# A change to a kernel

A Trainium2 kernel in raw Bass. Each change is traced through the code before it is run; then its result is given, and at the end why.

## The inputs

From the reference program:

~~~python
D_MODEL = 1024
BATCH = 1
SEQ = 256
DEPTH = 2
GRID_W = 64
CTX_LEN = 256
NORM_EPS = 1e-6
N_MOD = 6
HEAD_DIM = 64
N_Q_HEADS = 8
N_KV_HEADS = 2
GROUP = N_Q_HEADS // N_KV_HEADS
ATTN_W = N_Q_HEADS * HEAD_DIM
KV_W = N_KV_HEADS * HEAD_DIM
Q_BLOCK = 128
ROPE_THETA = 10000.0
HYENA_W = D_MODEL // 4
HYENA_SHORT = 3
HYENA_BANDS = 16
HYENA_EMB = 1 + 2 * HYENA_BANDS
HYENA_FFN = 64
HYENA_FAST_DECAY = 0.3
HYENA_SLOW_DECAY = 1.5
HYENA_TARGET = 1e-2
CONF_W = D_MODEL // 4
CONF_K = 31
N_BRANCH = 3
K_OFF = ATTN_W
HY_OFF = K_OFF + 2 * KV_W
CF_OFF = HY_OFF + 3 * HYENA_W
G_OFF = CF_OFF + 2 * CONF_W
IN_W = G_OFF + N_BRANCH * D_MODEL
N_EXPERTS = 16
N_GROUPS = 4
TOPK_GROUPS = 1
TOP_K = 2
EXPERT_FF = D_MODEL // 2
kernel_name = "hybrid_gated_attn_hyena_conformer_moe"
F32 = jnp.float32
~~~

The reference program's inputs, by name, type and shape:

~~~text
x: float32 [1, 256, 1024]
c: float32 [1, 1024]
ctx: float32 [1, 256, 1024]
c_ctx: float32 [1024]
w_mod: float32 [2, 1024, 6144]
b_mod: float32 [2, 6144]
g_norm1: float32 [2, 1024]
g_norm2: float32 [2, 1024]
w_in: float32 [2, 1024, 5120]
q_norm: float32 [2, 64]
k_norm: float32 [2, 64]
hy_short_w: float32 [2, 3, 768]
hy_short_b: float32 [2, 768]
hy_w1: float32 [2, 33, 64]
hy_b1: float32 [2, 64]
hy_w2: float32 [2, 64, 64]
hy_b2: float32 [2, 64]
hy_w3: float32 [2, 64, 512]
hy_freq: float32 [2, 64]
hy_bias: float32 [2, 256]
cf_dw_w: float32 [2, 31, 256]
cf_dw_b: float32 [2, 256]
cf_ln_g: float32 [2, 256]
cf_ln_b: float32 [2, 256]
p_attn: float32 [2, 512, 1024]
p_hyena: float32 [2, 256, 1024]
p_conv: float32 [2, 256, 1024]
w_out: float32 [2, 1024, 1024]
w_router: float32 [1024, 16]
b_router: float32 [16]
w_exp_gate: float32 [2, 16, 1024, 512]
w_exp_up: float32 [2, 16, 1024, 512]
w_exp_down: float32 [2, 16, 512, 1024]
~~~

## The kernel

This version passes the check below. Parts that the changes do not touch are left out, as marked.

~~~python
import math
from contextlib import ExitStack
import numpy as np
import concourse.bass as bass
from concourse import mybir
def shape_constants(seq, hyena_w):
    f = np.float32
    half, quarter = 32, 16
    t = np.arange(seq)
    inv = 10000.0 ** (-np.arange(0, half, 2) / half)
    row, col = (t // 64)[:, None] * inv, (t % 64)[:, None] * inv
    ang = np.concatenate([row, row, col, col], axis=-1).T
    cos, sin = np.cos(ang), np.sin(ang)
    rot = np.zeros((64, 64))
    for b in range(2):
        for i in range(quarter):
            rot[b * half + i, b * half + quarter + i] = -1.0
            rot[b * half + quarter + i, b * half + i] = 1.0
    rot2 = np.kron(np.eye(2), rot)
    theta = 2.0 * np.pi * (np.arange(seq) + 0.5) / (2 * seq)
    cc, ss = np.cos(np.outer(t, theta)), np.sin(np.outer(t, theta))
    tl = np.linspace(0.0, 1.0, seq)[:, None]
# ... lines 23 to 26 left out
    deltas = np.tile(np.linspace(lo, hi, hyena_w), 2)
# ... lines 28 to 42 left out
def hybrid_backbone(nc, A, out):
    f32, f32r, i32 = mybir.dt.float32, mybir.dt.float32r, mybir.dt.int32
    ALU, ACT, AX = mybir.AluOpType, mybir.ActivationFunctionType, mybir.AxisListType
    MUL, ADD, SUB = ALU.mult, ALU.add, ALU.subtract
    P = 128
    SEQ, D = A["x"].shape[1], A["x"].shape[2]
    DEPTH, NE, FF = A["w_mod"].shape[0], A["w_exp_gate"].shape[1], A["w_exp_gate"].shape[3]
    KT = D // P
    TOK = 2 * SEQ
    EPS = 1e-6
    UW = 256
    UE = KT * UW
    RING = 3
    BIG = 1.0e30
    NI = NE + (2 * TOK - 1) // P
    TWO_PI_HI, TWO_PI_LO, ROUND = 6.28125, 2 * math.pi - 6.28125, 1.5 * 2.0 ** 23
    PI = 3.1415925
    LAYER_SEMS = (
# ... lines 61 to 77 left out
    FIRST_GATE = len(units)
# ... lines 79 to 82 left out
    NU = len(units)
    at = {u: n for n, u in enumerate(units)}
    n_tiles = {"mod": 1, "in": 2, "gate": 2, "proj_h": 8, "proj_a": 4, "proj_c": 8, "out": 2}
# ... lines 86 to 103 left out
    def unit_view(buf, n):
        k = {"proj_h": 2, "proj_c": 2, "proj_a": 4}.get(units[n][0], KT)
        return buf[:, :].rearrange("p (k n) -> p k n", k=k)
    HEAD0 = FIRST_GATE - 1
    NH = 8
    H_SLOT = at["mod", 8]
    Q_SLOT, K_SLOT, KROT_SLOT = at["mod", 17], at["mod", 18], at["in", 4]
    U_SLOT, Y_SLOT = at["mod", 21], at["in", 7]
    ctx = ExitStack()
    with ctx:
        base = [-(-nc.sbuf_base // 64) * 64]
        LIMIT = nc.sbuf_usable_end
        def at_byte(name, shape, dt, off):
            size = 4 * int(np.prod(shape[1:]))
            assert off + size <= LIMIT, (name, off + size - LIMIT)
            return nc.alloc_sbuf_tensor_at(name, shape, dt, offset=off)
        def keep(name, shape, dt=f32):
            off = base[0]
            base[0] += -(-4 * int(np.prod(shape[1:])) // 32) * 32
            return at_byte(name, shape, dt, off)
        def region(kib):
            off = base[0]
            base[0] += int(kib * 1024)
            assert base[0] <= LIMIT, (base[0] - LIMIT)
            return off
# ... lines 129 to 132 left out
        headmean, before = keep("headmean", [P, P]), keep("before", [P, P])
        iota, rot = keep("iota", [P, P]), keep("rot", [P, P])
        headsum, fold, first = keep("headsum", [P, 2]), keep("fold", [4, 2]), keep("first", [P, 36])
# ... lines 136 to 146 left out
        CONV = region(4)
# ... lines 148 to 151 left out
        K = 1024
# ... lines 153 to 178 left out
        H = at_byte("H", [P, 2, 2, SEQ], f32, R9)
        zraw = at_byte("zraw", [P, 4, TOK], f32, R3)
        zsq = at_byte("zsq", [P, 4, TOK], f32, R3 + 8 * K)
# ... lines 182 to 194 left out
        Y = at_byte("Y", [P, 2, 2, TOK], f32, R6)
# ... lines 196 to 226 left out
        HU, EW, EP = UE // 2, 12, 6
        stage_b = at_byte("stage_b", [P, 4 * HU], f32, R3)
        stage_c = at_byte("stage_c", [P, 2 * HU], f32, R5 + 4 * K)
        def half_unit(bufs, s):
            return bufs[s // 2][:, (s % 2) * HU:(s % 2 + 1) * HU]
        def estage(j):
            if j < 6:
                return half_unit(stage, j)
            return stage_b[:, (j - 6) * HU:(j - 5) * HU] if j < 10 else stage_c[:, (j - 10) * HU:(j - 9) * HU]
# ... lines 236 to 239 left out
        bank = [ctx.enter_context(nc.psum_tensor(f"bank{i}", [P, 512], f32)) for i in range(8)]
        x_spill = nc.dram_tensor("x_spill", (P, KT * TOK), f32, kind="Internal").ap()
        y_rows = nc.dram_tensor("y_rows", ((NI + 1) * P, D), f32, kind="Internal").ap()
        def row_bank(b):
            return bank[b % 7]
        sems = {name: ctx.enter_context(nc.semaphore(name)) for name in LAYER_SEMS}
        numbers = sorted(x.num for x in sems.values())
        assert numbers == list(range(numbers[0], numbers[0] + len(numbers)))
        def sem(l, name):
            if name in LAYER_SEMS:
                return sems[name]
            if (l, name) not in sems:
                sems[l, name] = ctx.enter_context(nc.semaphore(f"{name}_{l}"))
            return sems[l, name]
        class Program:
            def __init__(self, eng, name):
                self.eng, self.steps, self.count = eng, sem("all", name), 0
            def step(self, ins):
                self.count += 1
                ins.then_inc(self.steps, 1)
            def sync(self):
                self.eng.wait_ge(self.steps, self.count)
            def then(self, ins):
                self.step(ins)
                self.sync()
        block = ctx.enter_context(nc.Block())
        def span(l):
            return TOK if l < DEPTH - 1 else SEQ
        def seqs(l):
            return span(l) // SEQ
        def small_loads(eng, l):
            def load(l, name, dst, src):
                eng.dma_start(dst, src).then_inc(sem(l, name), 16)
# ... lines 273 to 296 left out
        def _(sp):
            def load(l, name, dst, src):
                sp.dma_start(dst, src).then_inc(sem(l, name), 16)
            for name, t in (("c_ident", ident), ("c_ones", ones), ("c_headmean", headmean), ("c_before", before),
                            ("c_iota", iota), ("c_rot", rot), ("c_headsum", headsum), ("c_fold", fold),
                            ("c_first", first), ("c_cos", cosT), ("c_sin", sinT)):
                load("all", "const_in", t[:, :], A[name])
            for l in range(DEPTH):
                def unit(l, n):
                    if n >= RING:
                        sp.wait_ge(sem(l, "hi"), n - RING + 1)
                        sp.wait_ge(sem(l, "lo"), n - RING + 1)
                    sp.dma_start(unit_view(stage[n % RING], n), unit_source(l, n)).then_inc(sem("all", f"w{n % RING}"), 16)
                T = span(l)
                S = lambda name, l=l: sem(l, name)
# ... lines 312 to 336 left out
                def expert_unit(e, i, j):
                    sp.wait_ge(S("e_lo"), i * EW + j + 1)
                    if j == 8:
                        sp.sem_inc(sem("all", "passed"), 1)
                    w, r0, nr = ((A["w_exp_gate"], j % 4, 2 * P) if j < 4 else (A["w_exp_up"], j % 4, 2 * P) if j < 8
                                 else (A["w_exp_down"], j % 4, P))
                    src = w[l, bass.ds(e, 1), r0 * nr:(r0 + 1) * nr, :].rearrange("a (k p) n -> p (a k) n", p=P)
                    sp.dma_start(estage(j).rearrange("p (k n) -> p k n", k=nr // P), src).then_inc(S(f"ew{j}"), 16)
                def y_out(i):
                    sp.wait_ge(S("e_yev"), i + 1)
                    sp.dma_start(y_rows[bass.ds(i * P, P), :], yrow[:, :]).then_inc(S("y_out"), 16)
                def second_half(e, i):
                    for j in range(6, 10):
                        expert_unit(e, i, j)
                    y_out(i)
                    for j in range(10, EW):
                        expert_unit(e, i, j)
# ... lines 354 to 374 left out
        def _(pool):
            def load(l, name, dst, src):
                pool.dma_start(dst, src).then_inc(sem(l, name), 16)
            for l in range(DEPTH):
                T = span(l)
                S = lambda name, l=l: sem(l, name)
# ... lines 381 to 383 left out
                HALF = KT * TOK // 2
# ... lines 385 to 402 left out
                pool.sem_inc(sem("all", "engine_done"), 1)
        @block.scalar
        def _(act):
            a = Program(act, "act_steps")
            def fn(out_, in_, f, **kw):
                return nc.scalar.activation(out_, in_, f, **kw)
            def load(l, name, dst, src):
                act.dma_start(dst, src).then_inc(sem(l, name), 16)
            for l in range(DEPTH):
                T = span(l)
                NS = seqs(l)
                NF = 3 if NS == 2 else 2
                F0 = 0 if l == 0 else 2
                S = lambda name, l=l: sem(l, name)
                def split(n):
                    act.wait_ge(sem("all", f"w{n % RING}"), 16 * (l * len(range(n % RING, NU, RING)) + n // RING + 1))
                    if n >= RING:
                        act.wait_ge(S("zr"), first_tile[n - RING + 1])
                    fn(whi[n % RING][:, :], stage[n % RING][:, :], ACT.Copy).then_inc(S("hi"), 1)
                def tile_ready(m):
                    act.wait_ge(S("zr"), m + 1)
                def z(m):
                    return bank[m % 2]
                if l > 0:
                    act.wait_ge(sem("all", "layer_done"), l)
# ... lines 428 to 442 left out
                def squares(k0, k1):
                    for k in range(k0, k1):
                        mk = first_tile[at["out", 0]] + k
                        act.wait_ge(S(f"zf{mk % 2}"), mk // 2 + 1)
                        if k >= 2:
                            act.wait_ge(S("n2_stat"), k - 1)
                        fn(sq[:, k % 2, 0:T], xT[:, k, 0:T], ACT.Square).then_inc(S("n2_sq"), 1)
                split(0)
                split(1)
                for n, (kind, j) in enumerate(units):
# ... lines 453 to 455 left out
                    if kind == "out" and j >= 1:
                        squares(2 * j - 2, 2 * j)
                    if kind == "mod":
                        tile_ready(m)
                        if j >= 2:
                            act.wait_ge(S("modcol"), j - 1)
                        fn(modrow[:, j % 2, :], z(m)[0:4, 0:UW], ACT.Copy).then_inc(S(f"zf{m % 2}"), 1)
                    if n - F0 in (2, 4):
                        i = (n - F0) // 2 - 1
                        act.wait_ge(S("f_arg"), i + 1)
                        fn(fh[:, i, :], fh[:, i, :], ACT.Sin).then_inc(S("f_sin"), 1)
                    if n in (0, 1):
                        for k in range(4 * n, 4 * n + 4):
                            if l == 0:
                                act.wait_ge(sem("all", "xt_dve" if k % 2 else "xt_act"), k // 2 + 1)
                            fn(sq1[:, k, :], xT[:, k, :], ACT.Square).then_inc(S("n1_sq"), 1)
                    if n == F0 + 6:
                        for t in range(2):
                            act.wait_ge(S("f_raw"), t + 1)
# ... lines 475 to 486 left out
                    if kind == "in" and j < 2:
                        for t in range(2):
# ... lines 489 to 491 left out
                            act.wait_ge(S(f"zf{(m + t) % 2}"), (m + t) // 2 + 1)
                            fn(zsq[:, i, 0:T], zraw[:, i, 0:T], ACT.Square).then_inc(S("q_sq"), 1)
                    if n == 4:
                        act.wait_ge(S("mean_sq"), 1)
                        fn(rs[:, :], rs[:, :], ACT.Sqrt).then_inc(S("root"), 1)
                    if kind == "in" and j == 2:
# ... lines 498 to 503 left out
                    if n == Q_SLOT + 1:
                        act.wait_ge(S("mean_sq"), 2)
                        NQ = (T // P) * NH
                        fl = rsq[:, :, :].rearrange("p t h -> p (t h)")
                        fn(fl[:, 0:NQ], fl[:, 0:NQ], ACT.Sqrt).then_inc(S("root"), 1)
                    if n == K_SLOT:
                        act.wait_ge(S("vrows"), 1)
                        fn(vr[:, :, :].rearrange("p t n -> p (t n)"), bank[5][:, :], ACT.Copy).then_inc(S("v_ok"), 1)
                    if kind == "in" and 3 <= j < 6:
                        for t in range(2):
# ... lines 514 to 517 left out
                            if i < 4:
                                act.wait_ge(S("q_ok"), 4)
                            fn(zraw[:, i % 4, 0:T], z(m + t)[:, 0:T], ACT.Copy).then_inc(S(f"zf{(m + t) % 2}"), 1)
                    if n == K_SLOT + 1:
                        act.wait_ge(S("mean_sq"), 3)
                        fn(krs[:, :], krs[:, :], ACT.Sqrt).then_inc(S("root"), 1)
                    if n == U_SLOT:
# ... lines 525 to 578 left out
                    if n == at["gate", 9]:
                        act.wait_ge(S("mean_sq"), 4)
                        fn(crs[:, 0:T], crs[:, 0:T], ACT.Sqrt).then_inc(S("root"), 1)
                    if n == at["gate", 10]:
# ... lines 583 to 592 left out
                squares(KT - 2, KT)
                act.wait_ge(S("mean_sq"), 5)
                fn(rs[:, 0:T], rs[:, 0:T], ACT.Sqrt).then_inc(S("root"), 1)
                act.wait_ge(S("zr"), total)
                act.sem_inc(S("e_hi"), EW)
                act.sem_inc(S("y_out"), 16)
                NT = T // P
                def rows_high(b):
                    t, c = b % NT, b // NT
                    act.wait_ge(S("rows"), b + 1)
                    fn(t_hi[:, t, c * 512:(c + 1) * 512], row_bank(b)[:, :], ACT.Copy).then_inc(S("row_hi"), 1)
# ... lines 604 to 618 left out
                def esplit(i, j):
                    act.wait_ge(S(f"ew{j}"), (i + 1) * 16)
                    act.wait_ge(S("e_used"), i * EW + j + 1)
                    fn(half_unit(whi, j % EP), estage(j), ACT.Copy).then_inc(S("e_hi"), 1)
                def gathered(i):
                    act.wait_ge(S("e_used"), i * EW - 4 + EP)
                    for c in range(2):
                        act.wait_ge(S("g_hi"), i * 2 + c + 1)
                        fn(xg_hi[:, 4 * c:4 * c + 4, :].rearrange("p k n -> p (k n)"), bank[2 + c][:, :], ACT.Copy).then_inc(S("xg_hi"), 1)
                def y_evac(i):
                    act.wait_ge(S("y_out"), i * 16 + 16)
                    act.wait_ge(S("e_used"), i * EW + EP)
                    for c in range(2):
                        ins = fn(yrow[:, c * 512:(c + 1) * 512], bank[6 + c][:, :], ACT.Copy)
                    ins.then_inc(S("e_yev"), 1)
# ... lines 634 to 654 left out
                with act.Fori(0, last) as i:
                    item(i, True)
                item(last, False)
                y_evac(last + 1)
# ... lines 659 to 665 left out
        def _(dve):
            v = Program(dve, "dve_steps")
            V = nc.vector
            def tt(o, x, y, op):
                return V.tensor_tensor(o, x, y, op)
            def ts(o, x, s1, s2, op0, op1=None):
                return V.tensor_scalar(o, x, s1, s2, op0, op1) if op1 is not None else V.tensor_scalar(o, x, s1, None, op0)
            def stt(o, x, s, y, op0, op1):
                return V.scalar_tensor_tensor(out=o, in0=x, scalar=s, in1=y, op0=op0, op1=op1)
            V.memset(cst[:, :, :].bitcast(f32), 0.0).then_inc(sem("all", "cst_zero"), 1)
            V.memset(zero_rows[:, :], 0.0).then_inc(sem("all", "zeros"), 1)
            v.then(V.memset(glu[:, :, :, :], 0.0))
            dve.wait_ge(sem("all", "const_in"), 11 * 16)
            for l in range(DEPTH):
                T = span(l)
                NS = seqs(l)
                NF = 3 if NS == 2 else 2
                F0 = 0 if l == 0 else 2
                NT = T // P
                S = lambda name, l=l: sem(l, name)
                def split(n):
                    dve.wait_ge(S("hi"), n + 1)
                    if n >= RING:
                        dve.wait_ge(S("zr"), first_tile[n - RING + 1])
                    tt(wlo[n % RING][:, :], stage[n % RING][:, :], whi[n % RING][:, :].bitcast(f32), SUB).then_inc(S("lo"), 1)
                def tile_ready(m):
                    dve.wait_ge(S("zr"), m + 1)
                def z(m):
                    return bank[m % 2]
                def vcol(c):
                    return vec[:, c:c + 1]
                def modulation(half):
                    lo_, hi_ = (0, 32) if half == 0 else (32, 96)
                    dve.wait_ge(S("modcol"), 8 if half == 0 else 24)
                    b = vec[:, lo_ // 2:hi_ // 2].unsqueeze(2).to_broadcast([P, (hi_ - lo_) // 2, 2])
                    v.then(tt(modT[:, lo_:hi_].rearrange("p (c s) -> p c s", s=2), bank[7][:, lo_:hi_].rearrange("p (c s) -> p c s", s=2), b, ADD))
                    sc = (16, 64)[half]
                    g = vec[:, 48 + 8 * half:56 + 8 * half].unsqueeze(2).to_broadcast([P, KT, 2])
                    src = modT[:, sc:sc + 16].rearrange("p (k s) -> p k s", s=2)
                    v.then(ts(amp[:, half, :, :], src, 1.0, None, ADD))
                    v.then(tt(amp[:, half, :, :], amp[:, half, :, :], g, MUL))
                def shift(chunk, k, s):
                    c = chunk * 16 + 2 * k + s
                    return modT[:, c:c + 1]
                def inverse_rms(name, T_, bnk):
                    dve.wait_ge(S(f"{name}_stat"), KT)
                    ts(rs[:, 0:T_], bnk[:, 0:T_], 1.0 / D, EPS, MUL, ADD).then_inc(S("mean_sq"), 1)
                    dve.wait_ge(S("root"), 1 if name == "n1" else 5)
                    v.then(V.reciprocal(rs[:, 0:T_], rs[:, 0:T_]))
# ... lines 715 to 720 left out
                def vectors():
                    dve.wait_ge(S("vecT"), 1)
                    V.tensor_copy(vec[:, :], bank[6][:, 0:NVEC1 + NVEC2]).then_inc(S("vec_ok"), 1)
# ... lines 724 to 731 left out
                def sine_argument(i):
                    dve.wait_ge(S("f_mm"), i + 1)
                    dve.wait_ge(S("vec_ok"), 1)
                    f, n_ = fh[:, i, :], habs[0:64, 0, 0:SEQ]
                    v.then(ts(f, bank[3][0:64, 0:SEQ], vec[0:64, 96 + i:97 + i], vec[0:64, 98:99], ADD, MUL))
                    v.then(ts(n_, f, 1.0 / (2 * math.pi), ROUND, MUL, ADD))
                    v.then(ts(n_, n_, ROUND, None, SUB))
                    v.then(stt(f, n_, -TWO_PI_HI, f, MUL, ADD))
                    v.then(stt(f, n_, -TWO_PI_LO, f, MUL, ADD))
                    ts(f, f, PI, -PI, ALU.min, ALU.max).then_inc(S("f_arg"), 1)
                def taps(k0, k1):
                    for k in range(k0, min(k1, 31)):
                        for t in range(2):
                            src = glu[:, t, 0:NS, k:k + SEQ]
                            dst = conv[:, t, 0:T].rearrange("p (s n) -> p s n", s=NS)
                            w = vcol(NVEC1 + 2 * k + t)
                            if k == 0:
                                v.step(ts(dst, src, w, vcol(88 + t), MUL, ADD))
                            else:
                                dve.wait_ge(v.steps, v.count - 1)
                                v.step(stt(dst, src, w, dst, MUL, ADD))
                    v.sync()
# ... lines 754 to 756 left out
                for n, (kind, j) in enumerate(units):
# ... lines 758 to 766 left out
                    if n + 2 < NU and kind not in ("proj_h", "proj_a", "proj_c"):
                        split(n + 2)
                    if n == F0 and l > 0:
                        vectors()
                    if n - F0 in (1, 3):
                        sine_argument((n - F0) // 2)
                    if n == F0 + 5:
                        dve.wait_ge(S("fil2_in"), 32)
                        for t in range(2):
                            dve.wait_ge(S("f_mm"), 3 + t)
                            tt(hfil[:, t, :], bank[4 + t][:, :], decay[:, t, :], MUL).then_inc(S("f_raw"), 1)
                    if n == at["mod", 16]:
                        dve.wait_ge(S("f_mm"), 5)
                        v.then(V.reciprocal(hinv[:, :], bank[6][:, :]))
                        for t in range(2):
                            v.then(tt(hfil[:, t, :], hfil[:, t, :], hinv[:, :], MUL))
                        v.then(V.memset(hfil[0:1, 0, SEQ:2 * SEQ], 0.0))
                        v.step(tt(hs[:, :, :], hfil[:, :, 0:SEQ], hfil[:, :, SEQ:2 * SEQ], ADD))
                        tt(hd[:, :, :], hfil[:, :, 0:SEQ], hfil[:, :, SEQ:2 * SEQ], SUB).then_inc(S("f_sd"), 1)
                    if n == 4:
                        inverse_rms("n1", TOK, bank[2])
                    if n == at["mod", 17]:
                        dve.wait_ge(S("f_mm"), 6)
                        v.step(V.tensor_copy(H[:, 0, :, :].rearrange("p f n -> p (f n)"), bank[3][:, :]))
                        V.tensor_copy(H[:, 1, :, :].rearrange("p f n -> p (f n)"), bank[4][:, :]).then_inc(S("H_ok"), 1)
                    if 1 <= n - H_SLOT <= KT:
                        k = n - H_SLOT
                        dve.wait_ge(S("h_hi"), k)
                        tt(h_lo[:, k - 1, :], hm[:, (k - 1) % 2, :], h_hi[:, k - 1, :].bitcast(f32), SUB).then_inc(S("h_lo"), 1)
                    if kind == "in" and j < 2:
                        for t in range(2):
                            i = 2 * j + t
                            dve.wait_ge(S(f"zf{(m + t) % 2}"), (m + t) // 2 + 1)
                            if i == 0:
                                dve.wait_ge(S("h_lo"), KT)
                            ts(q[:, i, 0:T], zraw[:, i, 0:T], vcol(94), None, MUL).then_inc(S("q_g"), 1)
                    if n == Q_SLOT:
                        dve.wait_ge(S("q_stat"), 1)
                        NQ = NT * NH
                        fl = rsq[:, :, :].rearrange("p t h -> p (t h)")
                        ts(fl[:, 0:NQ], bank[6][:, 0:NQ], 1.0, 64.0 * EPS, MUL, ADD).then_inc(S("mean_sq"), 1)
                    if n == Q_SLOT + 1:
                        dve.wait_ge(S("root"), 2)
                        v.then(V.reciprocal(fl[:, 0:NQ], fl[:, 0:NQ]))
                        for i in range(4):
                            dve.wait_ge(S("q_rot"), 4)
                            dve.wait_ge(S("q_g"), i + 1)
                            v.then(tt(ropet[:, i % 2, :], bank[2 + i // 2][:, (i % 2) * SEQ:(i % 2 + 1) * SEQ], sinT[:, :], MUL))
                            v.then(tt(q[:, i, 0:SEQ], q[:, i, 0:SEQ], cosT[:, :], MUL))
                            tt(q[:, i, 0:SEQ], q[:, i, 0:SEQ], ropet[:, i % 2, :], ADD).then_inc(S("q_ok"), 1)
                    if n == K_SLOT:
                        dve.wait_ge(S("k_stat"), 1)
                        ts(krs[:, :], bank[4][:, :], EPS, None, ADD).then_inc(S("mean_sq"), 1)
                    if n == K_SLOT + 1:
                        dve.wait_ge(S("root"), 3)
                        v.then(V.reciprocal(krs[:, :], krs[:, :]))
                        v.then(tt(kraw[:, :], kraw[:, :], krs[:, :], MUL))
                        ts(kraw[:, :], kraw[:, :], vcol(95), None, MUL).then_inc(S("k_g"), 1)
                    if n == KROT_SLOT + 1:
                        dve.wait_ge(S("k_rot"), 1)
# ... lines 827 to 837 left out
                    if kind == "in" and 3 <= j < 6:
                        for t in range(2):
# ... lines 840 to 842 left out
                            dst = zhy[:, i, 0:T].rearrange("p (s n) -> p s n", s=NS)
                            v.then(ts(dst, src, vcol(64 + 6 + i), vcol(82 + i), MUL, ADD))
                            v.then(stt(dst[:, :, 1:SEQ], src[:, :, 0:SEQ - 1], vcol(64 + i), dst[:, :, 1:SEQ], MUL, ADD))
                            stt(dst[:, :, 0:SEQ - 1], src[:, :, 1:SEQ], vcol(64 + 12 + i), dst[:, :, 0:SEQ - 1], MUL, ADD).then_inc(S("short"), 1)
# ... lines 847 to 866 left out
                    if n == at["in", 7]:
# ... lines 868 to 871 left out
                        dve.wait_ge(S("glu_ok"), 2)
                    if n == at["mod", 23]:
                        for t in range(2):
                            dve.wait_ge(S("y_hy"), t + 1)
# ... lines 876 to 905 left out
                    if 0 <= i < NH:
# ... lines 907 to 915 left out
                        for c in range(NT):
                            p_ = probs[:, c, :] if c < 2 else probs[:, 2, (c - 2) * 256:(c - 1) * 256]
                            ts(p_, p_, small[:, 12 + c:13 + c], None, MUL).then_inc(S("probs"), 1)
                    if 1 <= i <= NH and i % 2 == 0:
                        dve.wait_ge(S("oa_hi"), i // 2)
# ... lines 921 to 931 left out
                    if n == at["gate", 9]:
                        dve.wait_ge(S("cf_var"), 1)
                        ts(crs[:, 0:T], bank[6][:, 0:T], 1.0 / 256, EPS, MUL, ADD).then_inc(S("mean_sq"), 1)
                        dve.wait_ge(S("root"), 4)
                        v.then(V.reciprocal(crs[:, 0:T], crs[:, 0:T]))
# ... lines 937 to 955 left out
                def esplit(i, j):
                    dve.wait_ge(S("e_hi"), i * EW + j + 1 + EW)
                    dve.wait_ge(S("e_used"), i * EW + j + 1)
                    tt(half_unit(wlo, j % EP), estage(j), half_unit(whi, j % EP).bitcast(f32), SUB).then_inc(S("e_lo"), 1)
                def rows_low(b):
                    t, c = b % NT, b // NT
                    dve.wait_ge(S("row_hi"), b + 1)
                    tt(t_lo[:, t, c * 512:(c + 1) * 512], row_bank(b)[:, :], t_hi[:, t, c * 512:(c + 1) * 512].bitcast(f32), SUB).then_inc(S("row_lo"), 1)
# ... lines 964 to 970 left out
                W = NT * NE
# ... lines 972 to 991 left out
                def pick_first(values, width, order, key, best, view):
                    v.then(V.reduce_max(best, view(values), AX.X))
                    bb = best.unsqueeze(2).to_broadcast([P, NT, width])
                    v.then(tt(view(key), view(values), bb, ALU.is_equal))
                    oo = order.unsqueeze(1).to_broadcast([P, NT, width])
                    v.then(tt(view(key), view(key), oo, MUL))
                    v.then(V.reduce_max(best, view(key), AX.X))
                    v.then(tt(view(key), view(key), bb, ALU.is_equal))
# ... lines 1000 to 1021 left out
                counts = bank[7][:, 64:64 + NE]
                v.then(ts(chunks[:, :], counts, float(P), 1.0, ALU.is_gt, ADD))
                for c in range(2, TOK // P):
                    v.then(stt(chunks[:, :], counts, float(c * P), chunks[:, :], ALU.is_gt, ADD))
# ... lines 1026 to 1035 left out
                v.then(V.tensor_copy(items_i[0:1, 0:NI], item_f[0:1, :]))
                ts(items_i[0:1, NI:NI + 1], end[0:1, NE - 1:NE], -1.0, None, ADD).then_inc(S("items_ok"), 1)
                st = starts[:, :].unsqueeze(1).to_broadcast([P, NT, NE])
                v.then(ts(e3(row(6)), st, float(P), None, MUL))
                v.then(tt(row(7), row(6), bank[7][:, 0:W], ADD))
                v.step(V.memset(posm[:, :, :], 0.0))
                v.then(ts(item_base[:, :], iota[:, 0:NI + 1], float(P), -1.0, MUL, ADD))
                ib = item_base[:, :].unsqueeze(1).to_broadcast([P, NT, NI + 1])
                rel = rt[:, 8:10, :].rearrange("p a n -> p (a n)")[:, 0:NT * (NI + 1)].rearrange("p (t i) -> p t i", t=NT)
                for c in range(2):
# ... lines 1046 to 1049 left out
                    v.then(stt(posm[:, 0:NT, :], rel, 0.0, posm[:, 0:NT, :], ALU.max, ADD))
                    v.then(ts(rowid[:, c:c + 2 * NT - 1:2], tokv[:, 4 + c, 0:NT], float(P), None, ADD))
                v.then(ts(posm[:, :, :], posm[:, :, :], -1.0, None, ADD))
                def picks(i, col):
                    dve.wait_ge(S("g_lo"), i * 2 + 2)
                    for t in range(NT):
                        ins = ts(pick[:, t, :], iota[:, :], posm[:, t, col], None, ALU.is_equal)
                    ins.then_inc(S("pick"), 1)
                def gathered(i, c):
                    dve.wait_ge(S("g_lo"), i * 2 + c + 3)
                    dve.wait_ge(S("e_used"), i * EW - 4 + EP)
                    V.tensor_copy(xg_lo[:, 4 * c:4 * c + 4, :].rearrange("p k n -> p (k n)"), bank[4 + c][:, :]).then_inc(S("xg_lo"), 1)
# ... lines 1062 to 1086 left out
                with dve.Fori(0, last) as i:
                    item(i, True)
                item(last, False)
                dve.wait_ge(S("y_out"), (last + 3) * 16)
                dve.sem_inc(S("rows_ok"), 1)
                for t in range(NT + 1):
                    if t < NT:
                        dve.wait_ge(S(f"yg{t // 2}"), 4 * 16)
                        if t >= 2:
                            dve.wait_ge(S("combT"), t - 1)
                        v.then(ts(comb[:, t % 2, :], yg[:, t, 0, :], tokv[:, 1, t:t + 1], None, MUL))
                        stt(comb[:, t % 2, :], yg[:, t, 1, :], tokv[:, 2, t:t + 1], comb[:, t % 2, :], MUL, ADD).then_inc(S("combined"), 1)
                    if t >= 1:
# ... lines 1100 to 1114 left out
                            V.tensor_copy(orow[:, t, c * 512:(c + 1) * 512], bank[2 * t + c][:, :]).then_inc(sem("all", "orow_ok"), 1)
                    dve.sem_inc(sem("all", "layer_done"), 1)
        @block.tensor
        def _(pe):
            MM = nc.tensor.matmul
            def T_(o, i, n=P):
                return nc.tensor.transpose(o, i, ident[0:n, 0:n])
            pe.wait_ge(sem("all", "const_in"), 11 * 16)
            for l in range(DEPTH):
                T = span(l)
                NS = seqs(l)
                NF = 3 if NS == 2 else 2
                F0 = 0 if l == 0 else 2
                NT = T // P
                S = lambda name, l=l: sem(l, name)
                if l > 0:
                    pe.wait_ge(sem("all", "layer_done"), l)
                    pe.sem_inc(sem("all", "passed"), 1)
                def vectors():
                    pe.wait_ge(S("vec_in"), 16 * 16)
                    T_(bank[6][:, 0:NVEC1], vrow1[0:NVEC1, :], NVEC1)
                    T_(bank[6][:, NVEC1:NVEC1 + NVEC2], vrow2[0:NVEC2, :], NVEC2).then_inc(S("vecT"), 1)
                if l == 0:
                    vectors()
                    pe.wait_ge(sem("all", "c_silu"), 1)
# ... lines 1140 to 1151 left out
                def unit_ready(n):
                    pe.wait_ge(S("lo"), n + 1)
                def tile_free(m):
                    if m >= 2:
                        pe.wait_ge(S(f"zf{m % 2}"), m // 2)
                def three(o, w, x_, start, stop):
                    MM(o, w[0], x_[0], start=start, stop=False)
                    MM(o, w[0], x_[1], start=False, stop=False)
                    return MM(o, w[1], x_[0], start=False, stop=stop)
                def mod_columns(jj):
                    mm = first_tile[at["mod", jj]]
                    pe.wait_ge(S(f"zf{mm % 2}"), mm // 2 + 1)
                    if jj == 8:
                        pe.wait_ge(S("mod_done"), 1)
                    for c in range(2):
                        col = (2 * jj + c) * 2
                        ins = MM(bank[7][:, col:col + 2], modrow[:, jj % 2, c * P:(c + 1) * P], fold[:, :], start=True, stop=True)
                    ins.then_inc(S("modcol"), 1)
                def square_sums(k0, k1):
                    for k in range(k0, k1):
                        pe.wait_ge(S("n2_sq"), k + 1)
                        MM(bank[2][:, 0:T], ones[:, :], sq[:, k % 2, 0:T], start=(k == 0), stop=(k == KT - 1)).then_inc(S("n2_stat"), 1)
                mods = 0
                for n, (kind, j) in enumerate(units):
                    m = first_tile[n]
                    unit_ready(n)
                    hi, lo = unit_view(whi[n % RING], n), unit_view(wlo[n % RING], n)
                    if kind == "mod":
                        tile_free(m)
                        if n == 0 and l == 0:
# ... lines 1182 to 1186 left out
                    if kind in ("in", "gate", "out"):
                        if kind == "in" and j == 2:
                            N = TOK
                        else:
                            N = T
# ... lines 1192 to 1202 left out
                    if kind in ("proj_h", "proj_a", "proj_c"):
# ... lines 1204 to 1206 left out
                        for t in range(n_tiles[kind]):
# ... lines 1208 to 1211 left out
                            ins.then_inc(S("zr"), 1)
                    if n == F0 and l > 0:
                        vectors()
                    if kind == "out" and j >= 1:
                        square_sums(2 * j - 2, 2 * j)
                    upto = sum(1 for u in units[:n + 1] if u[0] == "mod")
                    if not (kind == "mod" and j not in (7, 23)):
                        target = upto
                    else:
                        target = upto - 1
                    while mods < target:
                        mod_columns(mods)
                        mods += 1
                    if n == F0:
                        pe.wait_ge(S("fil_in"), 16 * 5)
                        MM(bank[3][0:64, 0:SEQ], fw1[:, :], feat[:, :], start=True, stop=True).then_inc(S("f_mm"), 1)
                    if n in (1, 2):
                        for k in range(4 * n - 4, 4 * n):
                            pe.wait_ge(S("n1_sq"), k + 1)
                            MM(bank[2][:, :], ones[:, :], sq1[:, k, :], start=(k == 0), stop=(k == KT - 1)).then_inc(S("n1_stat"), 1)
                    if n == F0 + 2:
                        pe.wait_ge(S("f_sin"), 1)
                        MM(bank[3][0:64, 0:SEQ], fw2[:, :], fh[:, 0, :], start=True, stop=True).then_inc(S("f_mm"), 1)
                    if n == F0 + 4:
                        pe.wait_ge(S("f_sin"), 2)
                        for t in range(2):
                            MM(bank[4 + t][:, :], fh[:, 1, t * P:(t + 1) * P], fw3[:, :], start=True, stop=True).then_inc(S("f_mm"), 1)
                    if n == F0 + 6:
                        pe.wait_ge(S("f_abs"), 2)
                        for t in range(2):
                            ins = MM(bank[6][:, :], ones[:, :], habs[:, t, :], start=(t == 0), stop=(t == 1))
                        ins.then_inc(S("f_mm"), 1)
                    if n == at["in", 1]:
                        pe.wait_ge(S("f_sd"), 1)
                        for f in range(2):
                            o = bank[3][:, f * SEQ:(f + 1) * SEQ]
                            for t in range(2):
                                MM(o, fwd0[:, 0, t, f * P:(f + 1) * P], hs[:, t, :], start=(t == 0), stop=False)
                            MM(o, ones[0:1, :], hrow_d[:, :], start=False, stop=True)
                        for f in range(2):
                            o = bank[4][:, f * SEQ:(f + 1) * SEQ]
                            for t in range(2):
                                ins = MM(o, fwd0[:, 1, t, f * P:(f + 1) * P], hd[:, t, :], start=(t == 0), stop=(t == 1))
                        ins.then_inc(S("f_mm"), 1)
                    if n == Q_SLOT:
                        pe.wait_ge(S("q_sq"), 4)
                        for i in range(4):
                            for t in range(NT):
                                c = t * NH + 2 * i
                                ins = MM(bank[6][:, c:c + 2], zsq[:, i, t * P:(t + 1) * P], headsum[:, :], start=True, stop=True)
                        ins.then_inc(S("q_stat"), 1)
                        pe.wait_ge(S("H_ok"), 1)
                        for i in range(4):
                            pe.wait_ge(S("q_g"), i + 1)
                            MM(bank[2 + i // 2][:, (i % 2) * SEQ:(i % 2 + 1) * SEQ], rot[:, :], q[:, i, 0:SEQ], start=True, stop=True).then_inc(S("q_rot"), 1)
                    if n == K_SLOT:
                        pe.wait_ge(S("k_sq"), 1)
                        pe.wait_ge(S("H_ok"), 1)
                        MM(bank[4][:, :], headmean[:, :], ksq[:, :], start=True, stop=True).then_inc(S("k_stat"), 1)
                        mv = first_tile[at["in", 2]] + 1
                        pe.wait_ge(S(f"zf{mv % 2}"), mv // 2 + 1)
                        for t in range(4):
                            ins = T_(bank[5][:, t * P:(t + 1) * P], vT[:, t * P:(t + 1) * P])
                        ins.then_inc(S("vrows"), 1)
                    if n == KROT_SLOT:
                        pe.wait_ge(S("k_g"), 1)
                        MM(bank[4][:, 0:SEQ], rot[:, :], kraw[:, 0:SEQ], start=True, stop=True).then_inc(S("k_rot"), 1)
                    if n == U_SLOT:
                        pe.wait_ge(S("v_ok"), 1)
                        pe.wait_ge(S("q_ok"), 4)
                        pe.wait_ge(S("u"), 2)
                        for b in range(2):
                            for s in range(NS):
                                for c in range(2):
                                    o = s * SEQ + c * P
                                    ins = T_(bank[5 + b][:, o:o + P], zhy[:, 2 + c, s * SEQ + b * P:s * SEQ + (b + 1) * P])
                            ins.then_inc(S("uT"), 1)
                    if n == at["in", 6]:
                        pe.wait_ge(S("tab_in"), 32)
# ... lines 1291 to 1319 left out
                    if 0 <= i < NH:
                        if i == 0:
                            pe.wait_ge(S("k_ok"), 1)
                            pe.wait_ge(S("q_ok"), 4)
                        else:
                            pe.wait_ge(S("exp"), NT * i)
                        b0 = 64 * (i % 2)
                        kk = kd[b0:b0 + 64, i // 4, :]
                        for c in range(NT):
                            qq = q[b0:b0 + 64, i // 2, c * P:(c + 1) * P]
                            if c < 2:
                                ins = MM(bank[2 + c][:, :], qq, kk, start=True, stop=True)
                            else:
                                ins = MM(bank[4][:, (c - 2) * 256:(c - 1) * 256], qq, kk[:, SEQ:TOK], start=True, stop=True)
                        ins.then_inc(S("score"), 1)
                    if 1 <= i <= NH:
# ... lines 1336 to 1404 left out
                def gather(i, q0, q1):
                    for q_ in range(q0, q1):
                        part, kk = q_ // KT, q_ % KT
                        c, k = kk // 4, kk % 4
                        src, b0, name = (t_hi, 2, "g_hi") if part == 0 else (t_lo, 4, "g_lo")
                        if q_ == 0:
                            pe.wait_ge(S("pick"), i + 1)
                        for t in range(NT):
                            ins = MM(bank[b0 + c][:, k * P:(k + 1) * P], src[:, t, kk * P:(kk + 1) * P], pick[:, t, :], start=(t == 0), stop=(t == NT - 1))
                        if k == 3:
                            ins.then_inc(S(name), 1)
                GSTEPS = (0, 1, 2, 3, 5, 6, 7, 9, 12) if NT == 4 else (0, 0, 1, 2, 3, 4, 5, 6, 9)
# ... lines 1417 to 1472 left out
_INS = ["x", "c", "ctx", "c_ctx", "w_mod", "b_mod", "g_norm1", "g_norm2", "w_in", "q_norm", "k_norm",
# ... lines 1474 to 1476 left out
def kernel(**inputs):
# ... lines 1478 to 1488 left out
    for name, a in arrays.items():
        aps[name[3:]] = nc.dram_tensor(name, a.shape, _mybir.dt.from_np(a.dtype), kind="ExternalInput").ap()
    out = nc.dram_tensor("out_0", inputs["x"].shape, _mybir.dt.float32, kind="ExternalOutput").ap()
# ... lines 1492 to 1495 left out
~~~

## The check

Each version is built for the chip and then run in the instruction-level simulator with its race detector on. The run must end, and the outputs must be finite and agree with the reference within bounds. A version can fail by a data race, a semaphore race, a deadlock, NaN or inf, wrong values, a read of memory that it has not written, or a refusal by the build. The simulator fills memory that was never written with NaN and refuses most reads of bytes that still belong to an earlier tile.

## Change 1, to the kernel above

~~~diff
--- before.py
+++ after.py
@@ -412,7 +412,7 @@
                 T = span(l)
                 NS = seqs(l)
                 NF = 3 if NS == 2 else 2
-                F0 = 0 if l == 0 else 2
+                F0 = 0 if l == 0 else 4
                 S = lambda name, l=l: sem(l, name)
                 def split(n):
                     act.wait_ge(sem("all", f"w{n % RING}"), 16 * (l * len(range(n % RING, NU, RING)) + n // RING + 1))
@@ -680,7 +680,7 @@
                 T = span(l)
                 NS = seqs(l)
                 NF = 3 if NS == 2 else 2
-                F0 = 0 if l == 0 else 2
+                F0 = 0 if l == 0 else 4
                 NT = T // P
                 S = lambda name, l=l: sem(l, name)
                 def split(n):
@@ -785,7 +785,7 @@
                         tt(hd[:, :, :], hfil[:, :, 0:SEQ], hfil[:, :, SEQ:2 * SEQ], SUB).then_inc(S("f_sd"), 1)
                     if n == 4:
                         inverse_rms("n1", TOK, bank[2])
-                    if n == at["mod", 17]:
+                    if n == at["mod", 19]:
                         dve.wait_ge(S("f_mm"), 6)
                         v.step(V.tensor_copy(H[:, 0, :, :].rearrange("p f n -> p (f n)"), bank[3][:, :]))
                         V.tensor_copy(H[:, 1, :, :].rearrange("p f n -> p (f n)"), bank[4][:, :]).then_inc(S("H_ok"), 1)
@@ -804,7 +804,7 @@
                         dve.wait_ge(S("q_stat"), 1)
                         NQ = NT * NH
                         fl = rsq[:, :, :].rearrange("p t h -> p (t h)")
-                        ts(fl[:, 0:NQ], bank[6][:, 0:NQ], 1.0, 64.0 * EPS, MUL, ADD).then_inc(S("mean_sq"), 1)
+                        ts(fl[:, 0:NQ], bank[5][:, 0:NQ], 1.0, 64.0 * EPS, MUL, ADD).then_inc(S("mean_sq"), 1)
                     if n == Q_SLOT + 1:
                         dve.wait_ge(S("root"), 2)
                         v.then(V.reciprocal(fl[:, 0:NQ], fl[:, 0:NQ]))
@@ -1124,7 +1124,7 @@
                 T = span(l)
                 NS = seqs(l)
                 NF = 3 if NS == 2 else 2
-                F0 = 0 if l == 0 else 2
+                F0 = 0 if l == 0 else 4
                 NT = T // P
                 S = lambda name, l=l: sem(l, name)
                 if l > 0:
@@ -1241,7 +1241,9 @@
                         for t in range(2):
                             ins = MM(bank[6][:, :], ones[:, :], habs[:, t, :], start=(t == 0), stop=(t == 1))
                         ins.then_inc(S("f_mm"), 1)
-                    if n == at["in", 1]:
+                    if n == at["in", 3]:
+                        pe.wait_ge(S("q_ok"), 4)
+                        pe.wait_ge(S("mean_sq"), 3)
                         pe.wait_ge(S("f_sd"), 1)
                         for f in range(2):
                             o = bank[3][:, f * SEQ:(f + 1) * SEQ]
@@ -1258,16 +1260,15 @@
                         for i in range(4):
                             for t in range(NT):
                                 c = t * NH + 2 * i
-                                ins = MM(bank[6][:, c:c + 2], zsq[:, i, t * P:(t + 1) * P], headsum[:, :], start=True, stop=True)
+                                ins = MM(bank[5][:, c:c + 2], zsq[:, i, t * P:(t + 1) * P], headsum[:, :], start=True, stop=True)
                         ins.then_inc(S("q_stat"), 1)
-                        pe.wait_ge(S("H_ok"), 1)
                         for i in range(4):
                             pe.wait_ge(S("q_g"), i + 1)
                             MM(bank[2 + i // 2][:, (i % 2) * SEQ:(i % 2 + 1) * SEQ], rot[:, :], q[:, i, 0:SEQ], start=True, stop=True).then_inc(S("q_rot"), 1)
                     if n == K_SLOT:
                         pe.wait_ge(S("k_sq"), 1)
-                        pe.wait_ge(S("H_ok"), 1)
                         MM(bank[4][:, :], headmean[:, :], ksq[:, :], start=True, stop=True).then_inc(S("k_stat"), 1)
+                        pe.wait_ge(S("mean_sq"), 2)
                         mv = first_tile[at["in", 2]] + 1
                         pe.wait_ge(S(f"zf{mv % 2}"), mv // 2 + 1)
                         for t in range(4):
@@ -1275,6 +1276,7 @@
                         ins.then_inc(S("vrows"), 1)
                     if n == KROT_SLOT:
                         pe.wait_ge(S("k_g"), 1)
+                        pe.wait_ge(S("H_ok"), 1)
                         MM(bank[4][:, 0:SEQ], rot[:, :], kraw[:, 0:SEQ], start=True, stop=True).then_inc(S("k_rot"), 1)
                     if n == U_SLOT:
                         pe.wait_ge(S("v_ok"), 1)
~~~

### Trace

1. The hunks in order.
 - ACT, DVE and PE (three hunks): `F0` for l = 1 goes from 2 to 4. This moves the filter MLP slots, the layer-1 `vectors()`, and their use of banks 3, 4, 5 and 6.
 - DVE: the copy of banks 3 and 4 into `H`, with `H_ok`, moves from `at["mod", 17]` to `at["mod", 19]`.
 - DVE: the q statistic is read from bank 5 instead of bank 6.
 - PE: the H transform moves from `at["in", 1]` to `at["in", 3]`, with new waits `q_ok` >= 4 and `mean_sq` >= 3.
 - PE at `Q_SLOT`: the q statistic goes to bank 5, and the `H_ok` wait is removed.
 - PE at `K_SLOT`: the `H_ok` wait is removed, and `mean_sq` >= 2 is added ahead of the transposes into bank 5.
 - PE at `KROT_SLOT`: `H_ok` >= 1 is added.

2. Slot numbers. The list of units is left out, so only constraints from printed lines are usable. IN_W and UW = 256 give in 0..7 before the gates, and there are 24 mods. `Q_SLOT` = mod 17 needs `q_sq` 4, so in 1 precedes it. `K_SLOT` = mod 18 needs `k_sq`, so in 2 precedes it. `h_lo` finishes at `H_SLOT` + 8. The numbering that fits is mods at 0..15, in i at 16+2i and mod 16+i at 17+2i: in 1 = 18, Q = 19, in 2 = 20, K = 21, in 3 = 22, mod 19 = 23, in 4 = 24, U = 27.

3. `F0` = 4, first trips of layer 1. Does PE meet DVE? PE at n = 4 finishes the mod tile, runs `vectors()` into bank 6 (`vecT` 1), then the first filter matmul into bank 3 (`f_mm` 1). DVE at n = 4 runs `split(6)`, which needs ACT's split of 6, gated by `zr` >= first_tile[4]; that takes PE only through unit 3. It then waits `vecT`, copies `vec`, and goes on to `inverse_rms`. There `n1_stat` 8 came from PE at n = 1, 2, and ACT answers `mean_sq` 1 at its own n = 4. `tile_ready` on ACT at n = 4 needs PE's n = 4 tile, whose `zf0` >= 2 is ACT's copy at n = 2. No cycle.

4. Is `vec` used before slot 4 in layer 1? `modulation(0)` waits `modcol` 8, which is beyond n = 4, since column jj is issued one slot after its mod. `sine_argument(0)` at n = 5 waits `vec_ok`, so later DVE reads of `vec` follow the completed copy. `vectors()` running later only relaxes the loads it waits for.

5. The rest of the shifted filter.
 - DVE n = 5 sends `f_arg` 1, ACT n = 6 sends `f_sin` 1, and PE n = 6 rewrites bank 3 after it.
 - DVE n = 7, ACT n = 8 and PE n = 8 write banks 4 and 5 (`f_mm` 3, 4).
 - DVE n = 9 reads them and sends `f_raw`. PE n = 10 waits `f_abs` 2 before bank 6, and the ACT block gated by `f_raw` is at n = 10.
 - DVE at mod 16 (17) waits `f_mm` 5, which PE sends at 10.

 A possible cycle is DVE n = 9, where `h_hi` 1 is awaited. Its `f_raw` lines stand above that wait, so ACT's n = 10 wait is already served. Bank 6 holds `vec` until DVE's copy, and `f_raw` comes after that copy in a chain through `sine_argument`'s `vec_ok` wait, so the n = 10 write is ordered.

6. Does keeping `habs` or `fh` live two slots longer collide with `hm` or `h_hi`, which start near slot 8? Their allocations are left out, and so are the lines that write `hm` and `h_hi`. No overlap is printed, so nothing can be found here; it remains a risk.

7. q statistic in bank 5. The last earlier contents are the filter's second half, read by DVE for `f_raw` 2. PE waited `f_abs` 2 at slot 10, after that read, so the write at 19 is ordered. Columns run c = t·8+2i, up to 30:32 for NT = 4, and DVE reads 0:NQ = 0:32; for NT = 2 both use 0:16. Each group has start and stop in one matmul, so the zero region clears nothing still accumulating. Next writer: the four transposes at K (21). The new `mean_sq` >= 2 is incremented by the DVE instruction that reads bank 5, and PE waits for it first. That closes the bank conflict.

8. `H_ok` removed at Q. q rotation writes bank 2 halves for i = 0, 1 and bank 3 halves for i = 2, 3. Could bank 3 still hold unread data? H is not there yet. The last data were filter results, read by `sine_argument(1)` before `f_arg` 2, then `f_sin` 2, on which PE waited. Bank 2's n1 sums were read before `mean_sq` 1; the `q_g` increments come later, after DVE's `root` wait and reciprocal. Ordered.

9. `H_ok` removed at K. `k_stat` writes all of bank 4. The earlier bank 4 reader is `f_raw` 1, passed through `f_abs` 2. Fine.

10. H at in 3 (22). Bank 3 was last read by the rope multiplies for i = 2, 3; each is awaited through `v.then` before the `q_ok` increment, so `q_ok` 4 covers both. Bank 4 was read by the `krs` instruction, whose own increment is the third `mean_sq` (n1, q, k in DVE order). Neither count can be met early: `mean_sq` is incremented only by DVE on printed lines, and its 4th comes at gate 9. `f_sd` still guards `hs` and `hd`.

11. Deadlock at in 3? `q_ok` 4 comes at DVE slot 20 and needs `root` 2 (ACT at 20) and `q_rot` 4 (PE at 19). `mean_sq` 3 comes at DVE slot 21 and needs `k_stat` (PE at 21). DVE's `split(23)` at 21 needs `zr` through unit 20. PE at 22 has already issued its in-3 tiles before this block. ACT's `vrows` wait at 21 depends on PE's `mean_sq` 2, sent at DVE 19. All producers lie earlier.

12. `f_mm` 6 and `H_ok`. DVE at 23 waits `f_mm` 6, sent by PE at 22. PE at 24 waits `H_ok` after its in-4 tiles, while DVE at 23 needs only ACT's split of 25, gated by tiles before unit 23. DVE's in-3 work waits `zf` from ACT, which needs `q_ok` 4. The next write of bank 4 is the k rotation, which follows `k_g` and now `H_ok`; both H copies precede that increment on DVE's strict FIFO, and banks 3 and 4 are read only by those copies. The bank 3 copy carries only a step, but its instruction is ahead of the second copy on the same queue. Bank 3's next printed write is a score, after `k_ok`.

13. Is `H` visible to later DVE readers? `H_ok` goes to PE at 24, then `k_rot`, which DVE awaits at 25. The spectral use follows the U transforms at 27 and later. U's transposes write banks 5 and 6: bank 5 after `v_ok`, bank 6 after hinv's read, closed by `f_sd` at in 3.

14. `hs`, `hd` and `fwd0` are read four slots later. Whether an unseen buffer or table load reuses them before slot 22 is not printed. The lines for `tab_in` on the loading queues are left out.

15. Every bank handover that lost `H_ok` has a replacement. The riskiest access is the K transposes into bank 5, closed by `pe.wait_ge(S("mean_sq"), 2)`; the H writes into banks 3 and 4 come next, closed by `q_ok` 4 and `mean_sq` 3. No printed fault is found. The residual doubt is a data race through unseen buffer overlays. The forecast is a pass.

Verdict before the run: it passes the check (chance of passing: 72 in 100).

### Result

The version passed the check.

## Why change 1 passed

A near version failed with a data race:

~~~text
PsumBankConflict: PSUM bank conflict (core 0): PE WRITE(bank6) and the earlier DVE READ(bank6) both use PSUM bank 6, partitions 0-31, and nothing orders them: the earlier instruction is DVE instruction #69 and engine PE is only synchronized with DVE instructions through #68.
Prior Instruction I-2816 : DVE Reciprocal wait:S[f_mm]>=5 out=[dt.float32@hinv_106_set:[[512, 128], [1, 512]]] in=[dt.float32@bank6_set:[[512, 128], [1, 512]]]  update:S[dve_steps_all]++1
[cut]
~~~

From that version to this one:

~~~diff
--- before.py
+++ after.py
@@ -805,5 +805,5 @@
                         NQ = NT * NH
                         fl = rsq[:, :, :].rearrange("p t h -> p (t h)")
-                        ts(fl[:, 0:NQ], bank[6][:, 0:NQ], 1.0, 64.0 * EPS, MUL, ADD).then_inc(S("mean_sq"), 1)
+                        ts(fl[:, 0:NQ], bank[5][:, 0:NQ], 1.0, 64.0 * EPS, MUL, ADD).then_inc(S("mean_sq"), 1)
                     if n == Q_SLOT + 1:
                         dve.wait_ge(S("root"), 2)
@@ -1261,5 +1261,5 @@
                             for t in range(NT):
                                 c = t * NH + 2 * i
-                                ins = MM(bank[6][:, c:c + 2], zsq[:, i, t * P:(t + 1) * P], headsum[:, :], start=True, stop=True)
+                                ins = MM(bank[5][:, c:c + 2], zsq[:, i, t * P:(t + 1) * P], headsum[:, :], start=True, stop=True)
                         ins.then_inc(S("q_stat"), 1)
                         for i in range(4):
@@ -1269,4 +1269,5 @@
                         pe.wait_ge(S("k_sq"), 1)
                         MM(bank[4][:, :], headmean[:, :], ksq[:, :], start=True, stop=True).then_inc(S("k_stat"), 1)
+                        pe.wait_ge(S("mean_sq"), 2)
                         mv = first_tile[at["in", 2]] + 1
                         pe.wait_ge(S(f"zf{mv % 2}"), mv // 2 + 1)
~~~

The fragile place is the q statistic's PSUM bank. In the starting kernel PE waited `f_sd` at `at["in", 1]`, before `Q_SLOT`. DVE issues that increment after `V.reciprocal(hinv[:, :], bank[6][:, :])`, so bank 6 was free. Change 1 moves the wait to `at["in", 3]`, after `Q_SLOT`.

The near version still wrote the statistic to bank 6. The message names the Reciprocal reading bank 6 and says PE is synchronized only through DVE instruction #68, while the read is #69. The PE instruction is cut, but is likely the `headsum` matmul. PE's `lo` wait there covers `split(n + 2)`, issued at `at["mod", 16]` just ahead of the reciprocal, which is likely #68.

Bank 5's previous reader is the DVE multiply giving `f_raw`. PE's `f_abs` wait, as far as the printed ACT gate on `f_raw` shows, puts it before the new write. The move creates one new handover, to the `vT` transposes at `K_SLOT`; `pe.wait_ge(S("mean_sq"), 2)` closes it, because the DVE instruction reading bank 5 makes that increment. Bank 5 without that wait is not run.

The deciding rule is in the message: two engines on one bank and partitions need an ordering. The Trainium skill's PSUM page says every such pairing collides on trn2.

The trace in hindsight. The forecast was right. Step 7 decided it: it found bank 5's earlier reader behind `f_abs` and the next writer behind `mean_sq` 2. Step 13 also saw that hinv's read of bank 6 is closed by `f_sd` at in 3. The near version wrote bank 6 before that wait; the trace did not tie this to the move to bank 5.

Step 4 is false in "column jj is issued one slot after its mod": for j = 7 and 23 `target = upto`, so those columns go in the same slot; its conclusion stands.

Step 2's slot numbers are inferred, since the units list is left out. Steps 5, 7 and 9 lean on the unseen `f_abs` increment. The pass settles, for the simulator, the overlay doubts of steps 6 and 14.

To carry over. When a block that carries a semaphore wait is moved later on PE, list every PSUM bank write between its old and new place and find which earlier reads that wait had ordered, not only the reads its name suggests. When a result moves to another bank to escape this, check that bank's previous reader and next writer too.
